# A change to a kernel

A Trainium2 kernel in Tile. Each change is traced through the code before it is run; then its result is given, and at the end why.

## The inputs

From the reference program:

~~~python
D_MODEL = 1024
BATCH = 1
SEQ = 1024
DEPTH = 2
GRID_W = 64
CTX_LEN = 256
EPS = 1e-6
ROPE_THETA = 10000.0
N_MOD = 6
GROUP_W = D_MODEL // 4
CONV_W = GROUP_W
CONV_KSIZE = 31
GLA_HEADS = GROUP_W // 64
GLA_DV = 64
GLA_DK = 32
GLA_RANK = 16
GLA_TAU = 16.0
ATT_HEADS = GROUP_W // 64
ATT_KV_HEADS = ATT_HEADS // 2
ATT_DH = 64
RET_HEADS = GROUP_W // 64
RET_DV = 64
RET_DK = 32
CHUNK = 64
Q_BLOCK = 128
D_FF = 4 * D_MODEL
IN_SPLITS = (CONV_W, CONV_W,
             GLA_HEADS * GLA_DK, GLA_HEADS * GLA_DK, GLA_HEADS * GLA_DV, GLA_HEADS * GLA_DV, GLA_RANK,
             ATT_HEADS * ATT_DH, ATT_KV_HEADS * ATT_DH, ATT_KV_HEADS * ATT_DH,
             RET_HEADS * RET_DK, RET_HEADS * RET_DK, RET_HEADS * RET_DV, RET_HEADS * RET_DV)
P_IN = sum(IN_SPLITS)
MIX_W = CONV_W + GLA_HEADS * GLA_DV + ATT_HEADS * ATT_DH + RET_HEADS * RET_DV
kernel_name = 'hybrid_parallel_groups_prefix_ctx_dit'
_first_inputs = setup_inputs
_narrow_inputs = setup_inputs
~~~

The reference program's inputs, by name, type and shape:

~~~text
x: float32 [1, 1024, 1024]
c: float32 [1, 1024]
ctx: float32 [1, 256, 1024]
c_ctx: float32 [1024]
w_mod: float32 [2, 1024, 6144]
b_mod: float32 [2, 6144]
norm1_g: float32 [2, 1024]
norm2_g: float32 [2, 1024]
w_in: float32 [2, 1024, 2576]
conv_w_dw: float32 [2, 31, 256]
conv_b_dw: float32 [2, 256]
conv_ln_g: float32 [2, 256]
conv_ln_b: float32 [2, 256]
conv_w_pw: float32 [2, 256, 256]
conv_b_pw: float32 [2, 256]
gla_w_a_f: float32 [2, 16, 128]
gla_b_a_f: float32 [2, 128]
gla_w_a_b: float32 [2, 16, 128]
gla_b_a_b: float32 [2, 128]
gla_norm_g: float32 [2, 4, 64]
att_q_norm_g: float32 [2, 64]
att_k_norm_g: float32 [2, 64]
ret_norm_g: float32 [2, 4, 64]
w_out: float32 [2, 1024, 1024]
w_up: float32 [2, 1024, 4096]
w_down: float32 [2, 4096, 1024]
final_norm_g: float32 [1024]
~~~

## The kernel

This version passes the check below. Parts that the changes do not touch are left out, as marked.

~~~python
from contextlib import ExitStack
import numpy as np
import concourse.bass as bass
import concourse.tile as tile
from concourse import mybir
F32 = mybir.dt.float32
F32R = mybir.dt.float32r
I32 = mybir.dt.int32
AF = mybir.ActivationFunctionType
ALU = mybir.AluOpType
AX = mybir.AxisListType
D = 1024
KD = 8
NCTX = 256
NLAT = 1024
NT = NCTX + NLAT
NTILE = NT // 128
CT = NCTX // 128
FF = 4096
P_IN = 2576
EPS = 1e-6
FC = 256
SLAB = 1056
TOK = [(0, 256), (256, 512), (768, 512)]
C_CONV, C_GLA, C_GLAZ, C_GATE_R, C_ATT, C_RET, C_GATE_G = 0, 512, 1280, 1024, 1296, 1808, 2320
def _consts():
    p = np.arange(128)
    parts = {}
    parts["ident"] = np.eye(128)
    same = (p[:, None] // 64) == (p[None, :] // 64)
# ... lines 31 to 40 left out
    hp = lg[p // 32][:, None]
# ... lines 42 to 48 left out
    for nm, hd in (("ret", 32), ("att", 64)):
# ... lines 50 to 58 left out
    return np.ascontiguousarray(np.concatenate(list(parts.values()), axis=1).astype(np.float32)), off
CST, OFF = _consts()
VROWS = {}
# ... lines 62 to 64 left out
    VROWS[_n] = (_o, _c)
# ... lines 66 to 71 left out
    def get(self, name, side="left", bufs=1, **kw):
        cm = self.tc.tile_pool(name=name, bufs=bufs, side=side, **kw)
        self.open[name] = cm
        return cm.__enter__()
    def close(self, *names):
        for n in names:
            self.open.pop(n).__exit__(None, None, None)
def build(tc, a, cst, out, dbg=None):
    nc = tc.nc
    pools = Pools(tc)
    PS = bass.MemoryType.PSUM
    dbg = dbg or {}
    cpool = pools.get("cpool")
# ... lines 85 to 87 left out
    def bank():
        return psp.tile([128, 512], F32, tag="bank", name="bank")
# ... lines 90 to 94 left out
    ones = cpool.tile([128, 128], F32, name="ones")
    nc.gpsimd.memset(ones, 1.0)
    eps = cpool.tile([128, 1], F32, name="eps")
    nc.gpsimd.memset(eps, EPS)
    xdram = dram.tile([128, KD, NT], F32, name="xdram")
# ... lines 100 to 112 stand in the diff
            mm(ps, lh, rh, i == 0, False)
            mm(ps, lh, rl, False, False)
            mm(ps, ll, rh, False, i == n - 1)
    W = {}
# ... lines 117 to 121 left out
    def load_slab(src, k, n):
        st = W["p"].tile([128, SLAB], F32, tag="wst", name="wst", bufs=W["st"])
        if isinstance(src, list):
            o = 0
            v = st[:, :k * n].rearrange("p (k n) -> p k n", k=k)
            for s, w in src:
                nc.sync.dma_start(out=v[:, :, o:o + w], in_=s)
                o += w
        else:
            nc.sync.dma_start(out=st[:, :k * n].rearrange("p (k n) -> p k n", k=k), in_=src)
        hi = W["p"].tile([128, SLAB], F32R, tag="whi", name="whi")
        lo = W["p"].tile([128, SLAB], F32R, tag="wlo", name="wlo")
        split(hi[:, :k * n], lo[:, :k * n], st[:, :k * n])
        return (hi[:, :k * n].rearrange("p (k n) -> p k n", k=k), lo[:, :k * n].rearrange("p (k n) -> p k n", k=k))
    vecs = []
# ... lines 137 to 143 stand in the diff
    with tc.tile_pool(name="init", bufs=2) as ip:
        r = ip.tile([16, 128], F32, tag="rc", name="rc")
        nc.sync.dma_start(out=r[0:8, :], in_=a["c"].rearrange("o (k p) -> (o k) p", p=128))
# ... lines 147 to 153 stand in the diff
                src = a[n] if n == "final_norm_g" else a[n][l]
                if n in ("gla_norm_g", "ret_norm_g"):
                    src = src.rearrange("(c h) d -> c (h d)", c=2)
# ... lines 157 to 170 left out
            nc.sync.dma_start(out=wa[l][16:17, 128:256], in_=a["gla_b_a_b"][l:l + 1, :])
    def vec(l, name, i=0):
        o, _ = VROWS[name]
# ... lines 174 to 192 stand in the diff
                                    vec(l, ("norm1_g", "norm2_g")[which], k), op0=ALU.add, op1=ALU.mult)
    def act_tiles():
        r = []
        for t, (o, n) in enumerate(TOK):
            hi = actp.tile([128, KD, n], F32R, tag=f"ahi{t}", name=f"ahi{t}")
            lo = actp.tile([128, KD, n], F32R, tag=f"alo{t}", name=f"alo{t}")
            r.append((hi, lo))
        return r
    def rstd_bcast(pool, xt, n):
        acc = pool.tile([128, 512], F32, tag="nacc", name="nacc", bufs=1)
        nc.scalar.activation(acc[:, :n], xt[:, 0, :], AF.Square)
# ... lines 204 to 214 stand in the diff
        seg = 1 if t == 0 else 0
        r = rstd_bcast(pool, xt, n)
        hi, lo = dst
        for k in range(KD):
            s = pool.tile([128, 512], F32, tag="nsq", name="nsq", bufs=2)
            nc.vector.scalar_tensor_tensor(s[:, :n], xt[:, k, :], msc1[l][:, which, k, seg:seg + 1], r[:, :n],
                                           op0=ALU.mult, op1=ALU.mult)
            sh = mod(l, 3 * which, k, seg)
            nc.scalar.activation(hi[:, k, :], s[:, :n], AF.Identity, bias=sh)
            nc.vector.scalar_tensor_tensor(lo[:, k, :], s[:, :n], sh, hi[:, k, :].bitcast(F32),
                                           op0=ALU.add, op1=ALU.subtract)
    def new_x():
# ... lines 227 to 264 stand in the diff
        convp = pools.get("convp")
        u = convp.tile([128, 2, 1325], F32, name="u")
        for half in range(2):
# ... lines 268 to 294 stand in the diff
            uo = 15 if t == 0 else o + 30
# ... lines 296 to 321 stand in the diff
            yv = yacc[:, half, c_lo:c_lo + wtot]
            for tap in range(31):
                uv = u[:, half, c_lo + tap:c_lo + tap + wtot]
                wv = wdw[l][:, 2 * tap + half:2 * tap + half + 1]
                if tap == 0:
# ... lines 327 to 343 stand in the diff
                nc.sync.dma_start(out=attraw[i, :, 256:512], in_=st[:, 256:512])
            else:
# ... lines 346 to 352 stand in the diff
            t = 0 if i < 2 else (1 if i < 6 else 2)
            return y[t], i * 128 - TOK[t][0]
        mp = pools.get("mp", side="right", bufs=2)
        mc = {}
        for nm in ("maskf", "maskb", "tri", "ind", "retm", "blk", "retqf", "retqb", "retkd", "retdec", "cosret", "sinret"):
# ... lines 358 to 362 left out
        abuf = {}
        for nm in ("f", "b"):
            for j in range(2):
# ... lines 366 to 411 stand in the diff
                    mm3(b[:, 0:256], [(whi[:, k, ds], wlo[:, k, ds], shi[:, k, :], slo[:, k, :]) for k in range(2)])
                    hi, lo = y[t]
                    bp = vec(l, "conv_b_pw", d)
# ... lines 415 to 420 stand in the diff
            if first:
                src = part
# ... lines 423 to 440 stand in the diff
            (hi, lo), c0 = ytile(i)
            split(hi[:, yblk:yblk + 2, c0:c0 + 128], lo[:, yblk:yblk + 2, c0:c0 + 128], gt)
        def hs(h_):
            return slice(32 * h_, 32 * h_ + 32)
        def gla1(i):
            need_o = not (last and i < CT)
            rawt = glaraw[:, i, :]
            q, k, v, z = rawt[:, 0:128], rawt[:, 128:256], rawt[:, 256:512], rawt[:, 512:528]
            b = bank()
            tr(b[0:16, 0:128], z)
# ... lines 451 to 490 stand in the diff
                    tr(b[:, 256 + d_ * 128:256 + (d_ + 1) * 128], en[:, d_, :])
# ... lines 492 to 523 stand in the diff
                bo = bank()
                qe = mp.tile([128, 4, 128], F32, tag="gqeb", name="gqe2")
                nc.gpsimd.tensor_tensor(qe, gq[:, i, :][:, None, :].to_broadcast([128, 4, 128]), blkb, op=ALU.mult)
            for c in (1, 0):
                cs = slice(64 * c, 64 * c + 64)
                zero = first and c == 1
                if need_o and not zero:
                    for h_ in range(4):
                        mm(bo[cs, h_ * 64:(h_ + 1) * 64], qe[:, h_, cs], gsb, True, True)
# ... lines 533 to 553 stand in the diff
                sb = mc["sinret"][:, j * 16:(j + 1) * 16][:, None, None, :].to_broadcast([128, 8, 2, 16])
                nc.vector.tensor_tensor(t1, xv, cb, op=ALU.mult)
                nc.gpsimd.tensor_tensor(t2, xv, sb, op=ALU.mult)
                rv = rp.rearrange("p (h t d) -> p h t d", t=2, d=16)
                nc.vector.tensor_tensor(rv[:, :, 0, :], t1[:, :, 0, :], t2[:, :, 1, :], op=ALU.subtract)
# ... lines 559 to 574 stand in the diff
                tr(b[:, 128:256], k)
                kt = mp.tile([128, 128], F32, tag="rkt", name="rkt")
                nc.scalar.copy(kt, b[:, 128:256])
                nc.scalar.copy(rq[:, i, :], b[:, 0:128])
# ... lines 579 to 588 stand in the diff
                    mm(bo[:, os_], am[:, h_ * 128:(h_ + 1) * 128], v[:, os_], True, i == 0)
                    if i > 0:
# ... lines 591 to 599 stand in the diff
                bo = bank()
                if not first:
                    qe = mp.tile([128, 4, 128], F32, tag="rqe", name="rqe2")
                    nc.gpsimd.tensor_tensor(qe, rq[:, i, :][:, None, :].to_broadcast([128, 4, 128]),
                                            mc["retqb"].rearrange("p (h c) -> p h c", h=4), op=ALU.mult)
# ... lines 605 to 629 stand in the diff
        nc.sync.dma_start(out=sina.rearrange("p a b -> p (a b)"), in_=cslice("sinatt"))
        gain = ap_.tile([128, 6, 64], F32, name="gain", bufs=1)
        for h_ in range(6):
            src = a["att_q_norm_g" if h_ < 4 else "att_k_norm_g"][l:l + 1, :]
# ... lines 634 to 643 left out
        def att_prep(i):
# ... lines 645 to 650 left out
            xv = rw.rearrange("p (h d) -> p h d", d=64)[:, h0:6, :]
            sq = ap_.tile([128, 6, 64], F32, tag="asq", name="asq")
# ... lines 653 to 660 stand in the diff
                j = i - CT
                t1 = ap_.tile([128, 6, 2, 32], F32, tag="at1", name="at1")
                t2 = ap_.tile([128, 6, 2, 32], F32, tag="at2", name="at2")
# ... lines 664 to 710 left out
        def att_main(t, h_):
# ... lines 712 to 721 left out
            for j in kts:
                js = slice(j * 128, (j + 1) * 128)
                bs = bank()
# ... lines 725 to 750 stand in the diff
                o, n = TOK[t]
                nc.sync.dma_start(out=dbg["y"][0][:, :, o:o + n], in_=y[t][0].bitcast(F32))
                nc.sync.dma_start(out=dbg["y"][1][:, :, o:o + n], in_=y[t][1].bitcast(F32))
        open_w()
        xp, xt = new_x()
# ... lines 756 to 759 left out
        np_ = pools.get("nrm")
# ... lines 761 to 776 left out
        hp = pools.get("hp", bufs=2)
# ... lines 778 to 799 left out
        def down(c, t):
# ... lines 801 to 805 left out
            for d in range(8):
                ds = slice(d * 128, (d + 1) * 128)
# ... lines 808 to 818 stand in the diff
                o, n = TOK[t]
# ... lines 820 to 825 stand in the diff
                if t > 0:
                    nc.sync.dma_start(out=xdram[:, :, TOK[t][0]:TOK[t][0] + TOK[t][1]], in_=xt[t])
            pools.close("nrm", "xp")
# ... lines 829 to 869 left out
~~~

## The check

Each version is built for the chip and then run in the instruction-level simulator with its race detector on. The run must end, and the outputs must be finite and agree with the reference within bounds. A version can fail by a data race, a semaphore race, a deadlock, NaN or inf, wrong values, a read of memory that it has not written, or a refusal by the build. The simulator fills memory that was never written with NaN and refuses most reads of bytes that still belong to an earlier tile. Tile gives a tile its slot at its first write; tiles of one tag take their slots in the order in which the code first writes them, while other ready work may be reordered; a deadlock over slots is found when the kernel is built.

## Change 1, to the kernel above

~~~diff
--- before.py
+++ after.py
@@ -100,13 +100,28 @@
     attraw = dram.tile([NTILE, 128, 512], F32, name="attraw")
     retraw = dram.tile([NTILE, 128, 512], F32, name="retraw")
     gatedr = dram.tile([128, 4, NT], F32, name="gatedr")
+    sets = {"silu": "silu_and_others", "exp": "natural_log_exp_and_others"}
+    cur = {"set": None, "users": [], "load": None}
+    def act(out_, in_, func, want=None, **kw):
+        if want is not None and want != cur["set"]:
+            ld = nc.scalar.preload_act_table_set(sets[want]).ins
+            for u_ in cur["users"]:
+                after_(ld, u_)
+            cur.update(set=want, users=[], load=ld)
+        i_ = nc.scalar.activation(out_, in_, func, **kw).ins
+        if want is not None:
+            after_(i_, cur["load"])
+            cur["users"].append(i_)
+    def after_(after, before):
+        tc.add_manual_dep(after, before.name, mybir.DependencyInfo(mybir.DependencyClass.NoSync, mybir.DependencyReason.DATA),
+                          reason="table")
     def split(hi, lo, src):
         nc.scalar.copy(hi, src)
         nc.vector.tensor_tensor(lo, src, hi.bitcast(F32), op=ALU.subtract)
     def tr(ps, src, n=128):
         nc.tensor.transpose(ps, src, ident[:n, :n])
-    def mm(ps, lhsT, rhs, start, stop, free=False):
-        nc.tensor.matmul(ps, lhsT=lhsT, rhs=rhs, start=start, stop=stop, skip_group_check=free)
+    def mm(ps, lhsT, rhs, start, stop):
+        nc.tensor.matmul(ps, lhsT=lhsT, rhs=rhs, start=start, stop=stop)
     def mm3(ps, pairs):
         n = len(pairs)
         for i, (lh, ll, rh, rl) in enumerate(pairs):
@@ -137,7 +152,8 @@
     for l in range(2):
         vecs.append(cpool.tile([128, NV], F32, name=f"vec{l}"))
     wdw = [cpool.tile([128, 62], F32, name=f"wdw{l}") for l in range(2)]
-    scT = cpool.tile([128, KD, 2], F32, name="scT")
+    scT = cpool.tile([128, KD, 32], F32, name="scT")
+    nc.vector.memset(scT, 0.0)
     wa = [cpool.tile([17, 256], F32, name=f"wa{l}") for l in range(2)]
     mods = [cpool.tile([128, 48, 2], F32, name=f"mods{l}") for l in range(2)]
     msc1 = [cpool.tile([128, 2, KD, 2], F32, name=f"msc{l}") for l in range(2)]
@@ -147,7 +163,7 @@
         nc.sync.dma_start(out=r[8:16, :], in_=a["c_ctx"].rearrange("(k p) -> k p", p=128))
         b = bank()
         tr(b[:, 0:16], r, 16)
-        nc.scalar.activation(scT.rearrange("p k c -> p c k"), b[:, 0:16].rearrange("p (c k) -> p c k", c=2), AF.Silu)
+        act(scT[:, :, 0:2].rearrange("p k c -> p c k"), b[:, 0:16].rearrange("p (c k) -> p c k", c=2), AF.Silu, "silu")
         for l in range(2):
             r = ip.tile([NV, 128], F32, tag="rv", name="rv")
             for n, (o, c) in VROWS.items():
@@ -174,19 +190,45 @@
         return vecs[l][:, o + i:o + i + 1]
     def mod(l, which, k, seg):
         return mods[l][:, which * 8 + k, seg:seg + 1]
-    def emit_mods(l, pool, js, width=2):
-        wm = a["w_mod"][l].rearrange("(k p) n -> p k n", p=128)
-        for j0 in js:
-            st = pool.tile([128, KD, 128 * width], F32, tag="wm", name="wm", bufs=3)
-            nc.sync.dma_start(out=st, in_=wm[:, :, j0 * 128:(j0 + width) * 128])
-            b = bank()
-            for j in range(width):
+    def emit_mods(l, pool, parts):
+        o, _ = VROWS["b_mod"]
+        for p in parts:
+            for hf in range(2):
+                acc = bank()
                 for k in range(KD):
-                    mm(b[:, 2 * j:2 * j + 2], st[:, k, j * 128:(j + 1) * 128], scT[:, k, :], k == 0, k == KD - 1)
-            o, _ = VROWS["b_mod"]
-            nc.vector.tensor_tensor(
-                mods[l][:, j0:j0 + width, :], b[:, 0:2 * width].rearrange("p (j c) -> p j c", c=2),
-                vecs[l][:, o + j0:o + j0 + width].unsqueeze(2).to_broadcast([128, width, 2]), op=ALU.add)
+                    st = pool.tile([128, 4, 256], F32, tag="wm", name="wm", bufs=2)
+                    src = a["w_mod"][l][k * 128:(k + 1) * 128, p * 2048:(p + 1) * 2048].rearrange("r (q n) -> r q n", q=4)
+                    nc.gpsimd.dma_start(out=st, in_=src[:, :, hf * 256:(hf + 1) * 256])
+                    for q in range(4):
+                        mm(acc[32 * q:32 * q + 32, 0:256], scT[:, k, :], st[:, q, :], k == 0, k == KD - 1)
+                    yield
+                ev = pool.tile([128, 256], F32, tag="wme", name="wme", bufs=1)
+                nc.vector.tensor_copy(ev, acc[:, 0:256])
+                b = bank()
+                for j in range(2):
+                    tr(b[:, j * 128:(j + 1) * 128], ev[:, j * 128:(j + 1) * 128])
+                mv = mods[l][:, p * 16:(p + 1) * 16, :].rearrange("p (q f j) c -> p q f j c", q=4, f=2)[:, :, hf]
+                bv = vecs[l][:, o + p * 16:o + (p + 1) * 16].rearrange("p (q f j) -> p q f j", q=4, f=2)[:, :, hf]
+                nc.vector.tensor_tensor(mv, b[:, 0:256].rearrange("p (j q x) -> p q j x", j=2, q=4)[:, :, :, 0:2],
+                                        bv.unsqueeze(3).to_broadcast([128, 4, 2, 2]), op=ALU.add)
+                yield
+    def run(gens, width):
+        gens = iter(gens)
+        live = []
+        for g in gens:
+            live.append(g)
+            if len(live) == width:
+                break
+        while live:
+            for g in list(live):
+                if next(g, run) is run:
+                    live.remove(g)
+                    n_ = next(gens, None)
+                    if n_ is not None:
+                        live.append(n_)
+    def step(g, n_=1):
+        for _ in range(n_):
+            next(g, None)
     def emit_msc(l, which):
         for k in range(KD):
             nc.vector.tensor_scalar(msc1[l][:, which, k, :], mods[l][:, (1 + 3 * which) * 8 + k, :], 1.0,
@@ -204,11 +246,11 @@
         for k in range(1, KD):
             s = pool.tile([128, 512], F32, tag="nsq", name="nsq", bufs=2)
             nc.scalar.activation(s[:, :n], xt[:, k, :], AF.Square)
-            nc.vector.tensor_tensor(acc[:, :n], acc[:, :n], s[:, :n], op=ALU.add)
+            nc.gpsimd.tensor_tensor(acc[:, :n], acc[:, :n], s[:, :n], op=ALU.add)
         b = bank()
         mm(b[:, :n], ones, acc[:, :n], True, True)
-        nc.scalar.activation(acc[:, :n], b[:, :n], AF.Ln, bias=eps, scale=1.0 / D)
-        nc.scalar.activation(acc[:, :n], acc[:, :n], AF.Exp, scale=-0.5)
+        act(acc[:, :n], b[:, :n], AF.Ln, "exp", bias=eps, scale=1.0 / D)
+        act(acc[:, :n], acc[:, :n], AF.Exp, "exp", scale=-0.5)
         return acc
     def norm_mod(l, which, pool, xt, t, dst):
         n = TOK[t][1]
@@ -227,38 +269,68 @@
         xp = pools.get("xp")
         return xp, [xp.tile([128, KD, n], F32, name=f"x{t}") for t, (o, n) in enumerate(TOK)]
     open_w()
+    sg = pools.get("sg", side="right", bufs=2)
     xp, xt = new_x()
     np_ = pools.get("nrm")
-    with tc.tile_pool(name="xin", bufs=2, side="right") as xin:
-        emit_mods(0, xin, range(0, 16), width=1)
-        emit_msc(0, 0)
-        for i in range(NTILE):
-            src = a["ctx"][0, i * 128:(i + 1) * 128, :] if i < CT else a["x"][0, (i - CT) * 128:(i - CT + 1) * 128, :]
-            xi = xin.tile([128, D], F32, tag="xi", name="xi")
-            nc.sync.dma_start(out=xi, in_=src)
-            t = 0 if i < 2 else (1 if i < 6 else 2)
-            c0 = i * 128 - TOK[t][0]
-            for g in range(2):
-                b = bank()
-                for j in range(4):
-                    tr(b[:, j * 128:(j + 1) * 128], xi[:, (4 * g + j) * 128:(4 * g + j + 1) * 128])
-                dst = xt[t][:, 4 * g:4 * g + 4, c0:c0 + 128]
-                srcb = b.rearrange("p (j c) -> p j c", j=4)
-                if g:
-                    nc.scalar.copy(dst, srcb)
-                else:
-                    nc.vector.tensor_copy(dst, srcb)
-        h = act_tiles()
-        for t in range(3):
-            norm_mod(0, 0, np_, xt[t], t, h[t])
-            nc.sync.dma_start(out=xdram[:, :, TOK[t][0]:TOK[t][0] + TOK[t][1]], in_=xt[t])
-        emit_mods(0, xin, range(16, 48), width=1)
-        emit_msc(0, 1)
-    pools.close("nrm", "xp")
+    xin = pools.get("xin", side="right", bufs=2)
+    mg = emit_mods(0, sg, [0])
+    for i in range(NTILE):
+        src = a["ctx"][0, i * 128:(i + 1) * 128, :] if i < CT else a["x"][0, (i - CT) * 128:(i - CT + 1) * 128, :]
+        step(mg, 2)
+        t = 0 if i < 2 else (1 if i < 6 else 2)
+        c0 = i * 128 - TOK[t][0]
+        for g in range(2):
+            xi = xin.tile([128, 512], F32, tag="xi", name="xi", bufs=2)
+            nc.sync.dma_start(out=xi, in_=src[:, g * 512:(g + 1) * 512])
+            b = bank()
+            for j in range(4):
+                tr(b[:, j * 128:(j + 1) * 128], xi[:, j * 128:(j + 1) * 128])
+            dst = xt[t][:, 4 * g:4 * g + 4, c0:c0 + 128]
+            srcb = b.rearrange("p (j c) -> p j c", j=4)
+            if g:
+                nc.scalar.copy(dst, srcb)
+            else:
+                nc.vector.tensor_copy(dst, srcb)
+    step(mg, 20)
+    emit_msc(0, 0)
+    h = act_tiles()
+    for t in range(3):
+        norm_mod(0, 0, np_, xt[t], t, h[t])
+        nc.sync.dma_start(out=xdram[:, :, TOK[t][0]:TOK[t][0] + TOK[t][1]], in_=xt[t])
+    pools.close("xin", "nrm", "xp")
     for l in range(2):
         last = l == 1
         tts = [1, 2] if last else [0, 1, 2]
         w_in = a["w_in"][l].rearrange("(k p) n -> p k n", p=128)
+        def granule(pieces, width):
+            sl = []
+            for q in range(4):
+                srcs = [(w_in[:, 2 * q:2 * q + 2, c0:c0 + w], w) for c0, w in pieces]
+                sl.append(load_slab(srcs, 2, width))
+            return sl
+        def colA(sl, c0, t):
+            b = bank()
+            n = TOK[t][1]
+            hi, lo = h[t]
+            mm3(b[:, :n], [(sl[k // 2][0][:, k % 2, c0:c0 + 128], sl[k // 2][1][:, k % 2, c0:c0 + 128], hi[:, k, :], lo[:, k, :])
+                           for k in range(KD)])
+            return b
+        def tokB(sl, c0, w, i):
+            b = bank()
+            t = 0 if i < 2 else (1 if i < 6 else 2)
+            r0 = i * 128 - TOK[t][0]
+            hi, lo = h[t]
+            mm3(b[:, :w], [(hi[:, k, r0:r0 + 128], lo[:, k, r0:r0 + 128], sl[k // 2][0][:, k % 2, c0:c0 + w],
+                            sl[k // 2][1][:, k % 2, c0:c0 + w]) for k in range(KD)])
+            return b
+        sl = granule([(C_GATE_R, 256), (C_GATE_G, 256)], 512)
+        for t in tts:
+            o, n = TOK[t]
+            for j in range(4):
+                b = colA(sl, j * 128, t)
+                st = sg.tile([128, 512], F32, tag="gst", name="gst")
+                act(st[:, :n], b[:, :n], AF.Silu, "silu")
+                nc.sync.dma_start(out=gatedr[:, j, o:o + n], in_=st[:, :n])
         rawp = pools.get("rawp")
         yacc = rawp.tile([128, 2, 1295], F32, name="yacc")
         glaraw = rawp.tile([128, NTILE, 528], F32, name="glaraw")
@@ -268,27 +340,6 @@
             nc.gpsimd.memset(u[:, half, 0:15], 0.0)
             nc.gpsimd.memset(u[:, half, 271:286], 0.0)
             nc.gpsimd.memset(u[:, half, 1310:1325], 0.0)
-        def granule(pieces, width):
-            sl = []
-            for q in range(4):
-                srcs = [(w_in[:, 2 * q:2 * q + 2, c0:c0 + w], w) for c0, w in pieces]
-                sl.append(load_slab(srcs, 2, width))
-            return sl
-        def colA(sl, c0, t):
-            b = bank()
-            n = TOK[t][1]
-            hi, lo = h[t]
-            mm3(b[:, :n], [(sl[k // 2][0][:, k % 2, c0:c0 + 128], sl[k // 2][1][:, k % 2, c0:c0 + 128], hi[:, k, :], lo[:, k, :])
-                           for k in range(KD)])
-            return b
-        def tokB(sl, c0, w, i):
-            b = bank()
-            t = 0 if i < 2 else (1 if i < 6 else 2)
-            r0 = i * 128 - TOK[t][0]
-            hi, lo = h[t]
-            mm3(b[:, :w], [(hi[:, k, r0:r0 + 128], lo[:, k, r0:r0 + 128], sl[k // 2][0][:, k % 2, c0:c0 + w],
-                            sl[k // 2][1][:, k % 2, c0:c0 + w]) for k in range(KD)])
-            return b
         sl = granule([(C_CONV, 512)], 512)
         for t in tts:
             o, n = TOK[t]
@@ -296,26 +347,17 @@
             for half in range(2):
                 bg = colA(sl, 256 + half * 128, t)
                 th = convp.tile([128, 512], F32, tag="th", name="th", bufs=2)
-                nc.scalar.activation(th[:, :n], bg[:, :n], AF.Tanh, scale=0.5)
+                act(th[:, :n], bg[:, :n], AF.Tanh, "silu", scale=0.5)
                 ba = colA(sl, half * 128, t)
                 nc.vector.scalar_tensor_tensor(u[:, half, uo:uo + n], th[:, :n], 1.0, ba[:, :n], op0=ALU.add, op1=ALU.mult)
+        mg = emit_mods(0, sg, [1, 2] if l == 0 else [])
         sl = granule([(C_GLA, 512), (C_GLAZ, 16)], 528)
         for i in range(NTILE):
+            step(mg, 2)
             b = tokB(sl, 0, 264, i)
             nc.scalar.copy(glaraw[:, i, 0:264], b[:, 0:264])
             b = tokB(sl, 264, 264, i)
             nc.vector.tensor_copy(glaraw[:, i, 264:528], b[:, 0:264])
-        sl = granule([(C_RET, 512)], 512)
-        for i in range(NTILE):
-            st = convp.tile([128, 512], F32, tag="rst", name="rst", bufs=2)
-            if last and i < CT:
-                b = tokB(sl, 128, 384, i)
-                nc.vector.tensor_copy(st[:, 128:512], b[:, 0:384])
-                nc.sync.dma_start(out=retraw[i, :, 128:512], in_=st[:, 128:512])
-            else:
-                b = tokB(sl, 0, 512, i)
-                nc.vector.tensor_copy(st, b)
-                nc.sync.dma_start(out=retraw[i], in_=st)
         c_lo = 271 if last else 0
         wtot = 1024 if last else 1295
         for half in range(2):
@@ -327,17 +369,43 @@
                     nc.vector.tensor_scalar(yv, uv, wv, vec(l, "conv_b_dw", half), op0=ALU.mult, op1=ALU.add)
                 else:
                     nc.vector.scalar_tensor_tensor(yv, uv, wv, yv, op0=ALU.mult, op1=ALU.add)
-        sl = granule([(C_GATE_R, 256), (C_GATE_G, 256)], 512)
+        sl = granule([(C_RET, 512)], 512)
+        for i in range(NTILE):
+            step(mg, 2)
+            st = sg.tile([128, 512], F32, tag="rst", name="rst")
+            if last and i < CT:
+                b = tokB(sl, 128, 384, i)
+                nc.vector.tensor_copy(st[:, 128:512], b[:, 0:384])
+                nc.sync.dma_start(out=retraw[i, :, 128:512], in_=st[:, 128:512])
+            else:
+                b = tokB(sl, 0, 512, i)
+                nc.vector.tensor_copy(st, b)
+                nc.sync.dma_start(out=retraw[i], in_=st)
+        def ycv(t, hf):
+            yo = 0 if t == 0 else TOK[t][0] + 15
+            return yacc[:, hf, yo:yo + TOK[t][1]]
         for t in tts:
             o, n = TOK[t]
-            for j in range(4):
-                b = colA(sl, j * 128, t)
-                st = convp.tile([128, 512], F32, tag="gst", name="gst", bufs=2)
-                nc.scalar.activation(st[:, :n], b[:, :n], AF.Silu)
-                nc.sync.dma_start(out=gatedr[:, j, o:o + n], in_=st[:, :n])
+            b = bank()
+            for hf in range(2):
+                mm(b[:, :n], ones, ycv(t, hf), hf == 0, hf == 1)
+            b2 = bank()
+            for hf in range(2):
+                nc.vector.scalar_tensor_tensor(ycv(t, hf), b[:, :n], -1.0 / 256, ycv(t, hf), op0=ALU.mult, op1=ALU.add)
+                sq = convp.tile([128, 512], F32, tag="th", name="csq", bufs=2)
+                nc.scalar.activation(sq[:, :n], ycv(t, hf), AF.Square)
+                mm(b2[:, :n], ones, sq[:, :n], hf == 0, hf == 1)
+            r = convp.tile([128, 512], F32, tag="th", name="crs", bufs=2)
+            act(r[:, :n], b2[:, :n], AF.Ln, "exp", bias=eps, scale=1.0 / 256)
+            act(r[:, :n], r[:, :n], AF.Exp, "exp", scale=-0.5)
+            for hf in range(2):
+                nc.vector.tensor_tensor(ycv(t, hf), ycv(t, hf), r[:, :n], op=ALU.mult)
+        for t in tts:
+            for hf in range(2):
+                act(ycv(t, hf), ycv(t, hf), AF.Silu, "silu", bias=vec(l, "conv_ln_b", hf), scale=vec(l, "conv_ln_g", hf))
         sl = granule([(C_ATT, 512)], 512)
         for i in range(NTILE):
-            st = convp.tile([128, 512], F32, tag="rst", name="rst", bufs=2)
+            st = sg.tile([128, 512], F32, tag="rst", name="rst")
             if last and i < CT:
                 b = tokB(sl, 256, 256, i)
                 nc.scalar.copy(st[:, 256:512], b[:, 0:256])
@@ -346,7 +414,9 @@
                 b = tokB(sl, 0, 512, i)
                 nc.scalar.copy(st, b)
                 nc.sync.dma_start(out=attraw[i], in_=st)
-        pools.close("convp")
+        if l == 0:
+            emit_msc(0, 1)
+        pools.close("convp", "sg")
         close_w()
         y = act_tiles()
         def ytile(i):
@@ -366,46 +436,26 @@
                 abuf[nm, j] = mp.tile([128, 512], F32, name=f"ab{nm}{j}", bufs=1)
                 nc.gpsimd.memset(abuf[nm, j], 0.0)
         gq = mp.tile([128, NTILE, 128], F32, name="gq", bufs=1)
-        gkv = mp.tile([128, NTILE, 2, 64], F32, name="gkv", bufs=1)
+        gkv = mp.tile([128, NTILE, 2, 128], F32, name="gkv", bufs=1)
         gdec = mp.tile([128, NTILE, 2, 2], F32, name="gdec", bufs=1)
         gsf = mp.tile([128, 64], F32, name="gsf", bufs=1)
         gsb = mp.tile([128, 64], F32, name="gsb", bufs=1)
         rq = mp.tile([128, NTILE, 128], F32, name="rq", bufs=1)
-        rkv = mp.tile([128, NTILE, 64], F32, name="rkv", bufs=1)
+        rkv = mp.tile([128, NTILE, 128], F32, name="rkv", bufs=1)
         rsf = mp.tile([128, 64], F32, name="rsf", bufs=1)
         rsb = mp.tile([128, 64], F32, name="rsb", bufs=1)
         def conv_tail():
-            pieces = [(t, c) for t in tts for c in range(0, TOK[t][1], 256)]
-            def yv(t, c, hf):
-                yo = c + (0 if t == 0 else TOK[t][0] + 15)
-                return yacc[:, hf, yo:yo + 256]
-            for t, c in pieces:
-                b = bank()
-                for hf in range(2):
-                    mm(b[:, 0:256], ones, yv(t, c, hf), hf == 0, hf == 1)
-                b2 = bank()
-                for hf in range(2):
-                    nc.vector.scalar_tensor_tensor(yv(t, c, hf), b[:, 0:256], -1.0 / 256, yv(t, c, hf), op0=ALU.mult, op1=ALU.add)
-                    sq = mp.tile([128, 256], F32, tag="csq", name="csq", bufs=2)
-                    nc.scalar.activation(sq, yv(t, c, hf), AF.Square)
-                    mm(b2[:, 0:256], ones, sq, hf == 0, hf == 1)
-                r = mp.tile([128, 256], F32, tag="crs", name="crs", bufs=1)
-                nc.scalar.activation(r, b2[:, 0:256], AF.Ln, bias=eps, scale=1.0 / 256)
-                nc.scalar.activation(r, r, AF.Exp, scale=-0.5)
-                for hf in range(2):
-                    nc.vector.tensor_tensor(yv(t, c, hf), yv(t, c, hf), r, op=ALU.mult)
-            st = mp.tile([128, 2, 256], F32, tag="wpw", name="wpw", bufs=1)
+            st = mp.tile([128, 2, 256], F32, tag="gex", name="wpw")
             nc.sync.dma_start(out=st, in_=a["conv_w_pw"][l].rearrange("(k p) n -> p k n", p=128))
             whi = mp.tile([128, 2, 256], F32R, tag="wpwh", name="wpwh", bufs=1)
             wlo = mp.tile([128, 2, 256], F32R, tag="wpwl", name="wpwl", bufs=1)
             split(whi, wlo, st)
-            for t, c in pieces:
+            for t, c in [(t, c) for t in tts for c in range(0, TOK[t][1], 256)]:
                 shi = mp.tile([128, 2, 256], F32R, tag="gqef", name="shi")
                 slo = mp.tile([128, 2, 256], F32R, tag="gqeb", name="slo")
                 for hf in range(2):
-                    v_ = yv(t, c, hf)
-                    nc.scalar.activation(v_, v_, AF.Silu, bias=vec(l, "conv_ln_b", hf), scale=vec(l, "conv_ln_g", hf))
-                    split(shi[:, hf, :], slo[:, hf, :], v_)
+                    split(shi[:, hf, :], slo[:, hf, :], ycv(t, hf)[:, c:c + 256])
+                yield
                 for d in range(2):
                     b = bank()
                     ds = slice(d * 128, (d + 1) * 128)
@@ -415,6 +465,7 @@
                     nc.scalar.activation(hi[:, d, c:c + 256], b[:, 0:256], AF.Identity, bias=bp)
                     nc.vector.scalar_tensor_tensor(lo[:, d, c:c + 256], b[:, 0:256], bp, hi[:, d, c:c + 256].bitcast(F32),
                                                    op0=ALU.add, op1=ALU.subtract)
+                yield
         def finish(o_ps, part, first, i, norm_name, gate0, yblk):
             os_ = mp.tile([128, 4, 64], F32, tag="gla", name="fo")
             of = os_.rearrange("p h d -> p (h d)")
@@ -423,18 +474,23 @@
             else:
                 nc.vector.tensor_tensor(of, o_ps, part, op=ALU.add)
                 src = of
+            yield
             sq = mp.tile([128, 4, 64], F32, tag="gen", name="fsq")
             nc.scalar.activation(sq.rearrange("p h d -> p (h d)"), src, AF.Square)
             ss = mp.tile([128, 4], F32, tag="fss", name="fss")
             nc.vector.tensor_reduce(ss, sq, axis=AX.X, op=ALU.add)
-            nc.scalar.activation(ss, ss, AF.Ln, bias=eps, scale=1.0 / 64)
-            nc.scalar.activation(ss, ss, AF.Exp, scale=-0.5)
+            yield
+            act(ss, ss, AF.Ln, "exp", bias=eps, scale=1.0 / 64)
+            act(ss, ss, AF.Exp, "exp", scale=-0.5)
+            yield
             nc.vector.tensor_tensor(os_, src.rearrange("p (h d) -> p h d", h=4), ss.unsqueeze(2).to_broadcast([128, 4, 64]), op=ALU.mult)
+            yield
             b = bank()
             for hf in range(2):
                 tr(b[:, hf * 128:(hf + 1) * 128], of[:, hf * 128:(hf + 1) * 128])
             gt = mp.tile([128, 2, 128], F32, tag="gke", name="fg")
             nc.sync.dma_start(out=gt, in_=gatedr[:, gate0:gate0 + 2, i * 128:(i + 1) * 128])
+            yield
             for hf in range(2):
                 nc.vector.scalar_tensor_tensor(gt[:, hf, :], b[:, hf * 128:(hf + 1) * 128], vec(l, norm_name, hf), gt[:, hf, :],
                                                op0=ALU.mult, op1=ALU.mult)
@@ -451,40 +507,46 @@
             zt = mp.tile([17, 128], F32, tag="zt", name="zt")
             nc.gpsimd.memset(zt, 1.0)
             nc.scalar.copy(zt[0:16, :], b[0:16, 0:128])
+            yield
             b = bank()
             mm(b[:, 0:256], zt, wa[l], True, True)
+            yield
             ab = mp.tile([128, 256], F32, tag="gab", name="gab")
             nc.scalar.activation(ab, b[:, 0:256], AF.Abs)
-            nc.scalar.activation(ab, ab, AF.Exp, scale=-1.0)
-            nc.scalar.activation(ab, ab, AF.Ln, bias=1.0)
+            act(ab, ab, AF.Exp, "exp", scale=-1.0)
+            act(ab, ab, AF.Ln, "exp", bias=1.0)
             la = mp.tile([128, 256], F32, tag="gla", name="gla")
             nc.vector.scalar_tensor_tensor(la, b[:, 0:256], 0.0, ab, op0=ALU.min, op1=ALU.subtract)
-            b = bank()
-            for j in range(4):
-                mm(b[:, j * 128:(j + 1) * 128], mc["tri"][:, j * 128:(j + 1) * 128], la[:, (j // 2) * 128:(j // 2) * 128 + 128], True, True)
+            yield
             bd = bank()
             for d_ in range(2):
                 mm(bd[:, 2 * d_:2 * d_ + 2], la[:, d_ * 128:(d_ + 1) * 128], mc["ind"], True, True)
-            nc.scalar.activation(gdec[:, i, :, :].rearrange("p a b -> p (a b)"), bd[:, 0:4], AF.Exp)
+            act(gdec[:, i, :, :].rearrange("p a b -> p (a b)"), bd[:, 0:4], AF.Exp, "exp")
+            b = bank()
+            for j in range(4):
+                mm(b[:, j * 128:(j + 1) * 128], mc["tri"][:, j * 128:(j + 1) * 128], la[:, (j // 2) * 128:(j // 2) * 128 + 128], True, True)
+            yield
             ex = mp.tile([128, 4, 128], F32, tag="gex", name="gex")
-            nc.scalar.activation(ex.rearrange("p a b -> p (a b)"), b, AF.Exp)
+            act(ex.rearrange("p a b -> p (a b)"), b, AF.Exp, "exp")
             en = mp.tile([128, 2, 128], F32, tag="gen", name="gen")
             b4 = b.rearrange("p (a b) -> p a b", a=4)
             if need_o:
-                nc.scalar.activation(en, b4[:, 0:4:2, :], AF.Exp, scale=-1.0)
+                act(en, b4[:, 0:4:2, :], AF.Exp, "exp", scale=-1.0)
             ke = mp.tile([128, 2, 128], F32, tag="gke", name="gke")
             nc.vector.tensor_tensor(ke, ex[:, 1:4:2, :], k[:, None, :].to_broadcast([128, 2, 128]), op=ALU.mult)
-            bk = [bank(), bank()]
+            yield
             for c in range(2):
                 cs = slice(64 * c, 64 * c + 64)
+                bk = bank()
                 for d_ in range(2):
                     for h_ in range(4):
-                        mm(bk[c][hs(h_), d_ * 64:d_ * 64 + 64], ke[cs, d_, hs(h_)], v[cs, h_ * 64:(h_ + 1) * 64], True, True)
-                nc.scalar.copy(gkv[:, i, c, :], bk[c][:, 64:128])
+                        mm(bk[hs(h_), d_ * 64:d_ * 64 + 64], ke[cs, d_, hs(h_)], v[cs, h_ * 64:(h_ + 1) * 64], True, True)
+                nc.scalar.copy(gkv[:, i, c, :], bk[:, 0:128])
             if need_o:
                 qd = mp.tile([128, 2, 128], F32, tag="gqd", name="gqd")
                 nc.vector.tensor_tensor(qd, ex[:, 0:4:2, :], q[:, None, :].to_broadcast([128, 2, 128]), op=ALU.mult)
                 nc.vector.tensor_tensor(en, en, k[:, None, :].to_broadcast([128, 2, 128]), op=ALU.mult)
+                yield
                 b = bank()
                 for d_ in range(2):
                     tr(b[:, d_ * 128:(d_ + 1) * 128], qd[:, d_, :])
@@ -492,32 +554,38 @@
                 kt = mp.tile([128, 2, 128], F32, tag="gkt", name="gkt")
                 nc.scalar.copy(kt, b[:, 256:512].rearrange("p (a b) -> p a b", a=2))
                 nc.scalar.copy(gq[:, i, :], b[:, 128:256])
+                qes = []
                 for d_, nm in ((0, "f"), (1, "b")):
                     qe = mp.tile([128, 4, 128], F32, tag="gqe" + nm, name="gqe" + nm)
                     nc.vector.tensor_tensor(qe, b[:, d_ * 128:(d_ + 1) * 128][:, None, :].to_broadcast([128, 4, 128]), blkb, op=ALU.mult)
-                    if d_ == 0:
-                        qef = qe
+                    qes.append(qe)
+                qef = qes[0]
+                for d_, nm in ((0, "f"), (1, "b")):
+                    yield
                     bs = bank()
-                    mm(bs, kt[:, d_, :], qe.rearrange("p h c -> p (h c)"), True, True)
+                    mm(bs, kt[:, d_, :], qes[d_].rearrange("p h c -> p (h c)"), True, True)
                     nc.vector.copy_predicated(abuf[nm, i % 2].rearrange("p (h c) -> p h c", h=4), (maskf, maskb)[d_],
                                               bs.rearrange("p (h c) -> p h c", h=4))
+                yield
                 bo = bank()
             for c in range(2):
                 cs = slice(64 * c, 64 * c + 64)
                 if need_o:
+                    zero = i == 0 and c == 0
                     for h_ in range(4):
                         os_ = slice(h_ * 64, (h_ + 1) * 64)
-                        if c == 0:
-                            mm(bo[:, os_], abuf["f", i % 2][:, h_ * 128:(h_ + 1) * 128], v[:, os_], h_ == 0, False, True)
-                            mm(bo[:, os_], abuf["b", i % 2][:, h_ * 128:(h_ + 1) * 128], v[:, os_], False, False, True)
-                        if i > 0 or c > 0:
-                            mm(bo[cs, os_], qef[:, h_, cs], gsf, False, h_ == 3, True)
+                        ac = slice(h_ * 128 + 64 * c, h_ * 128 + 64 * c + 64)
+                        mm(bo[cs, os_], abuf["f", i % 2][:, ac], v[:, os_], True, False)
+                        mm(bo[cs, os_], abuf["b", i % 2][:, ac], v[:, os_], False, zero)
+                        if not zero:
+                            mm(bo[cs, os_], qef[:, h_, cs], gsf, False, True)
                 if i == 0 and c == 0:
-                    nc.vector.tensor_copy(gsf, bk[c][:, 0:64])
+                    nc.vector.tensor_copy(gsf, gkv[:, i, c, 0:64])
                 else:
-                    nc.vector.scalar_tensor_tensor(gsf, gsf, gdec[:, i, 0, c:c + 1], bk[c][:, 0:64], op0=ALU.mult, op1=ALU.add)
+                    nc.vector.scalar_tensor_tensor(gsf, gsf, gdec[:, i, 0, c:c + 1], gkv[:, i, c, 0:64], op0=ALU.mult, op1=ALU.add)
             if need_o:
                 nc.scalar.copy(rawt[:, 0:256], bo[:, 0:256])
+            yield
         def gla2(i, first):
             need_o = not (last and i < CT)
             if need_o:
@@ -533,21 +601,22 @@
                 if zero:
                     if need_o:
                         nc.vector.memset(bo[cs, 0:256], 0.0)
-                    nc.vector.tensor_copy(gsb, gkv[:, i, c, :])
+                    nc.vector.tensor_copy(gsb, gkv[:, i, c, 64:128])
                 else:
-                    nc.vector.scalar_tensor_tensor(gsb, gsb, gdec[:, i, 1, c:c + 1], gkv[:, i, c, :], op0=ALU.mult, op1=ALU.add)
+                    nc.vector.scalar_tensor_tensor(gsb, gsb, gdec[:, i, 1, c:c + 1], gkv[:, i, c, 64:128], op0=ALU.mult, op1=ALU.add)
             if need_o:
-                finish(bo[:, 0:256], glaraw[:, i, 0:256], False, i, "gla_norm_g", 0, 2)
+                yield from finish(bo[:, 0:256], glaraw[:, i, 0:256], False, i, "gla_norm_g", 0, 2)
         def ret1(i):
             need_o = not (last and i < CT)
             rawt = mp.tile([128, 512], F32, tag="rraw", name="rraw", bufs=2)
             c0 = 0 if need_o else 128
             nc.sync.dma_start(out=rawt[:, c0:], in_=retraw[i, :, c0:])
             v = rawt[:, 256:512]
+            yield
             if i >= CT:
                 rp = mp.tile([128, 256], F32, tag="rrp", name="rrp")
-                t1 = mp.tile([128, 8, 2, 16], F32, tag="rt1", name="rt1")
-                t2 = mp.tile([128, 8, 2, 16], F32, tag="rt2", name="rt2")
+                t1 = mp.tile([128, 8, 2, 16], F32, tag="rt1", name="rt1", bufs=1)
+                t2 = mp.tile([128, 8, 2, 16], F32, tag="rt2", name="rt2", bufs=1)
                 xv = rawt[:, 0:256].rearrange("p (h t d) -> p h t d", t=2, d=16)
                 j = i - CT
                 cb = mc["cosret"][:, j * 16:(j + 1) * 16][:, None, None, :].to_broadcast([128, 8, 2, 16])
@@ -559,16 +628,19 @@
                 nc.vector.tensor_tensor(rv[:, :, 1, :], t1[:, :, 1, :], t2[:, :, 0, :], op=ALU.add)
             else:
                 rp = rawt
+            yield
             q, k = rp[:, 0:128], rp[:, 128:256]
             kd = mp.tile([128, 2, 4, 32], F32, tag="rkd", name="rkd")
             for d_ in range(2):
                 nc.vector.tensor_tensor(kd[:, d_], k.rearrange("p (h d) -> p h d", h=4),
                                         mc["retkd"][:, 4 * d_:4 * d_ + 4].unsqueeze(2).to_broadcast([128, 4, 32]), op=ALU.mult)
+            yield
             bk = bank()
             for d_ in range(2):
                 for h_ in range(4):
                     mm(bk[hs(h_), d_ * 64:(d_ + 1) * 64], kd[:, d_, h_, :], v[:, h_ * 64:(h_ + 1) * 64], True, True)
-            nc.scalar.copy(rkv[:, i, :], bk[:, 64:128])
+            nc.scalar.copy(rkv[:, i, :], bk[:, 0:128])
+            yield
             if need_o:
                 b = bank()
                 tr(b[:, 0:128], q)
@@ -579,10 +651,12 @@
                 qe = mp.tile([128, 4, 128], F32, tag="rqe", name="rqe")
                 nc.vector.tensor_tensor(qe, b[:, 0:128][:, None, :].to_broadcast([128, 4, 128]),
                                         mc["retqf"].rearrange("p (h c) -> p h c", h=4), op=ALU.mult)
+                yield
                 bs = bank()
                 mm(bs, kt, qe.rearrange("p h c -> p (h c)"), True, True)
                 am = mp.tile([128, 512], F32, tag="ram", name="ram", bufs=1)
                 nc.vector.tensor_tensor(am, bs, mc["retm"], op=ALU.mult)
+                yield
                 bo = bank()
                 for h_ in range(4):
                     os_ = slice(h_ * 64, (h_ + 1) * 64)
@@ -591,9 +665,9 @@
                         mm(bo[:, os_], qe[:, h_, :], rsf, False, True)
                 nc.scalar.copy(glaraw[:, i, 256:512], bo[:, 0:256])
             if i == 0:
-                nc.vector.tensor_copy(rsf, bk[:, 0:64])
+                nc.vector.tensor_copy(rsf, rkv[:, i, 0:64])
             else:
-                nc.vector.scalar_tensor_tensor(rsf, rsf, mc["retdec"], bk[:, 0:64], op0=ALU.mult, op1=ALU.add)
+                nc.vector.scalar_tensor_tensor(rsf, rsf, mc["retdec"], rkv[:, i, 0:64], op0=ALU.mult, op1=ALU.add)
         def ret2(i, first):
             need_o = not (last and i < CT)
             if need_o:
@@ -605,25 +679,21 @@
                     for h_ in range(4):
                         mm(bo[:, h_ * 64:(h_ + 1) * 64], qe[:, h_, :], rsb, True, True)
             if first:
-                nc.vector.tensor_copy(rsb, rkv[:, i, :])
+                nc.vector.tensor_copy(rsb, rkv[:, i, 64:128])
             else:
-                nc.vector.scalar_tensor_tensor(rsb, rsb, mc["retdec"], rkv[:, i, :], op0=ALU.mult, op1=ALU.add)
+                nc.vector.scalar_tensor_tensor(rsb, rsb, mc["retdec"], rkv[:, i, 64:128], op0=ALU.mult, op1=ALU.add)
             if need_o:
-                finish(bo[:, 0:256], glaraw[:, i, 256:512], first, i, "ret_norm_g", 2, 6)
-        conv_tail()
+                yield from finish(bo[:, 0:256], glaraw[:, i, 256:512], first, i, "ret_norm_g", 2, 6)
+        gens = [conv_tail()]
         for i in range(NTILE):
-            gla1(i)
-            ret1(i)
-        order = list(range(CT - 1, -1, -1)) + list(range(NTILE - 1, CT - 1, -1))
-        for n_, i in enumerate(order):
-            gla2(i, n_ == 0)
-            ret2(i, n_ == 0)
+            gens += [gla1(i), ret1(i)]
+        run(gens, 5)
+        gens = []
+        for n_, i in enumerate(list(range(CT - 1, -1, -1)) + list(range(NTILE - 1, CT - 1, -1))):
+            gens += [gla2(i, n_ == 0), ret2(i, n_ == 0)]
+        run(gens, 4)
         pools.close("mp", "rawp")
         ap_ = pools.get("ap", bufs=2)
-        if not last:
-            emit_mods(1, ap_, range(0, 48, 1), width=1)
-            emit_msc(1, 0)
-            emit_msc(1, 1)
         cosa = ap_.tile([128, 8, 32], F32, name="cosa", bufs=1)
         sina = ap_.tile([128, 8, 32], F32, name="sina", bufs=1)
         nc.sync.dma_start(out=cosa.rearrange("p a b -> p (a b)"), in_=cslice("cosatt"))
@@ -653,8 +723,15 @@
             nc.scalar.activation(sq[:, h0:6, :], xv, AF.Square)
             ss = ap_.tile([128, 6], F32, tag="ass", name="ass")
             nc.vector.tensor_reduce(ss[:, h0:6], sq[:, h0:6, :], axis=AX.X, op=ALU.add)
-            nc.scalar.activation(ss[:, h0:6], ss[:, h0:6], AF.Ln, bias=eps, scale=1.0 / 64)
-            nc.scalar.activation(ss[:, h0:6], ss[:, h0:6], AF.Exp, scale=-0.5)
+            rs = ap_.tile([128, 6], F32, tag="ars", name="ars")
+            r2 = ap_.tile([128, 6], F32, tag="ar2", name="ar2")
+            act(rs[:, h0:6], ss[:, h0:6], AF.Ln, "exp", bias=eps, scale=1.0 / 64)
+            act(rs[:, h0:6], rs[:, h0:6], AF.Exp, "exp", scale=-0.5)
+            nc.vector.tensor_scalar(ss[:, h0:6], ss[:, h0:6], 1.0 / 64, EPS, op0=ALU.mult, op1=ALU.add)
+            nc.vector.tensor_tensor(r2[:, h0:6], rs[:, h0:6], rs[:, h0:6], op=ALU.mult)
+            nc.vector.tensor_tensor(r2[:, h0:6], r2[:, h0:6], ss[:, h0:6], op=ALU.mult)
+            nc.vector.tensor_scalar(r2[:, h0:6], r2[:, h0:6], -0.5, 1.5, op0=ALU.mult, op1=ALU.add)
+            nc.vector.tensor_tensor(ss[:, h0:6], rs[:, h0:6], r2[:, h0:6], op=ALU.mult)
             nc.vector.tensor_tensor(xv, xv, ss[:, h0:6].unsqueeze(2).to_broadcast([128, nh, 64]), op=ALU.mult)
             nc.vector.tensor_tensor(xv, xv, gain[:, h0:6, :], op=ALU.mult)
             if i >= CT:
@@ -725,26 +802,30 @@
                 mm(bs[:, :n], ka[:, kv, js], qa[:, h_, o:o + n], True, False)
                 mm(bs[:, :n], kb[:, kv, js], qb[:, :n], False, True)
                 p = ap_.tile([128, 512], F32, tag="aP", name="aP", bufs=4)
-                nc.scalar.activation(p[:, :n], bs[:, :n], AF.Exp, scale=0.125)
+                act(p[:, :n], bs[:, :n], AF.Exp, "exp", scale=0.125)
                 mm(bo[:, :n], ve[:, j, kv, vo:vo + 128], p[:, :n], j == 0, j == kts[-1])
             r0 = 0 if h_ % 2 == 0 else 64
             s0 = 64 - r0
             rc = ap_.tile([128, 512], F32, tag="arc", name="arc", bufs=2)
-            nc.scalar.activation(rc[r0:r0 + 64, :n], bo[s0:s0 + 64, :n], AF.Ln)
-            nc.scalar.activation(rc[r0:r0 + 64, :n], rc[r0:r0 + 64, :n], AF.Exp, scale=-1.0)
+            act(rc[r0:r0 + 64, :n], bo[s0:s0 + 64, :n], AF.Ln, "exp")
+            act(rc[r0:r0 + 64, :n], rc[r0:r0 + 64, :n], AF.Exp, "exp", scale=-1.0)
             nc.vector.tensor_tensor(rc[r0:r0 + 64, :n], bo[r0:r0 + 64, :n], rc[r0:r0 + 64, :n], op=ALU.mult)
             hi, lo = y[t]
             blk = 4 + h_ // 2
             split(hi[r0:r0 + 64, blk, :], lo[r0:r0 + 64, blk, :], rc[r0:r0 + 64, :n])
         for i in range(NTILE):
             att_prep(i)
-        for t in tts:
+        def maxes(t, h_):
             o, n = TOK[t]
-            for h_ in range(4):
-                for j in range(n // 128):
-                    att_max(o // 128 + j, h_)
-            for h_ in range(4):
-                att_main(t, h_)
+            for j in range(n // 128):
+                att_max(o // 128 + j, h_)
+        seq = [(t, h_) for t in tts for h_ in range(4)]
+        for n_ in range(2):
+            maxes(*seq[n_])
+        for n_, u_ in enumerate(seq):
+            att_main(*u_)
+            if n_ + 2 < len(seq):
+                maxes(*seq[n_ + 2])
         pools.close("ap")
         if "y" in dbg and dbg.get("l", 0) == l:
             for t in tts:
@@ -808,11 +889,16 @@
                 b = bank()
                 mm3(b[:, :n], [(wd[c][f][0][:, 0, ds], wd[c][f][1][:, 0, ds], hh[:, f, :n], hl[:, f, :n]) for f in range(NF)])
                 nc.vector.scalar_tensor_tensor(xt[t][:, d, :], b[:, :n], mod(l, 5, d, seg), xt[t][:, d, :], op0=ALU.mult, op1=ALU.add)
+        mg = emit_mods(1, hp, [0, 1, 2] if not last else [])
         up(*units[0])
         for i, u_ in enumerate(units):
+            step(mg, 2)
             if i + 1 < len(units):
                 up(*units[i + 1])
             down(*u_)
+        if not last:
+            emit_msc(1, 0)
+            emit_msc(1, 1)
         pools.close("hp")
         if "x" in dbg and dbg.get("l", 0) == l:
             for t in tts:
@@ -820,6 +906,7 @@
                 nc.sync.dma_start(out=dbg["x"][:, :, o:o + n], in_=xt[t])
         np_ = pools.get("nrm")
         if not last:
+            sg = pools.get("sg", side="right", bufs=2)
             h = act_tiles()
             for t in range(3):
                 norm_mod(1, 0, np_, xt[t], t, h[t])
~~~

### Trace

1. Hunks in order.
- a. `act`, `after_`: table preloads with NoSync edges; `mm` loses `free`.
- b. `scT` becomes [128, 8, 32], zeroed; Silu writes columns 0:2.
- c. `emit_mods` becomes a generator: tags `wm` (bufs 2), `wme`, banks `acc`, `b`; `run` and `step` added.
- d. `rstd_bcast` add moves to GpSimd.
- e. Pool `sg`; `xi` halved; `step(mg, 2)` per tile, then `step(mg, 20)`.
- f. Gate granule moves first (`gst` in `sg`); `mg` for parts [1, 2] stepped in the GLA and RET loops; conv norm moves up on tag `th`; `emit_msc(0, 1)`.
- g. `gkv`, `rkv` widen to 128; `wpw` joins tag `gex`; mixers become generators, `run(gens, 5)` and `run(gens, 4)`.
- h. Newton step in `att_prep`; `maxes` interleaved.
- i. `emit_mods(1, hp, [0, 1, 2])` stepped per MLP unit; `sg` reopened.

2. Index check of `emit_mods`. A `w_mod` column is p·2048 + q·512 + hf·256 + j·128 + r, so its block is p·16 + q·4 + hf·2 + j. `(q f j)` with q=4, f=2 gives the same block. `acc` row 32q+c is transposed to `b` column j·128 + 32q + c, which `(j q x)` and `0:2` select. All 128 rows of `acc[:, 0:256]` are written because `scT` has 32 columns, 30 of them zero. The four groups sit in four quadrants of one bank; the Trainium skill (PSUM — Partial Sum Buffer) states that groups in different quadrants are independent. The indices agree.

3. Step counts. A part has 2·(8+1) = 18 yields. Part 0 gets 20 + 20 steps. Parts [1, 2] need 36 and get 20 + 20, before `emit_msc(0, 1)`. Layer 1 needs 54: `FF/FC` = 16 chunks times 3 token tiles suggests 48 units, 96 steps; the definition of `units` is left out. `mods[1]` is complete if there are at least 27 units.

4. Slot of `acc`. It stays live across 8 yields while `tokB` takes 2 banks per trip, 8 banks in four trips. Those banks are each released by their own copy, which does not depend on `acc`, so holding one slot makes no cycle. The `bufs` of `psp` is left out; PSUM has 8 banks.

5. Conv norm on tag `th` (2 slots): `csq` 0 and `csq` 1 are released by their `mm(b2...)`, and `crs` is written from `b2` after both. The next `csq` takes the other slot. No cycle arises. `ycv(1)` is 271:783 and `ycv(2)` is 783:1295, inside what the tap loop writes when `c_lo = 271`.

6. `run(gens, 5)` by hand. Segments: `conv_tail` 10 yields in layer 0 (5 pieces); `gla1` with `need_o` 10 yields; `ret1` 6 yields, removed on its 7th call. A replacement starts the round after a removal.
- Round 1: conv, g0, r0, g1, r1 start. Round 7: r0, r1 end; g2, r2 start in round 8.
- Round 11: conv, g0, g1 removed; g3, r3, g4 start in round 12. List: g2, r2, g3, r3, g4.
- Round 14: r2 ends; r4 starts in round 15.
- g2 runs segment s in round 7+s; g3 and g4 run segment s in round 11+s.

7. Does program order of the states hold? `gsf` is updated in segment 10: g0, g1 in round 10 in list order, g2 in 17, g3 then g4 in 21. `rsf` is updated in segment 7: rounds 7, 7, 14, 18, 21. The order is right so far. `abuf[nm, i % 2]`: g3 and g4 differ in parity; g2 writes in rounds 15–16 and reads in 17, g4 writes in 19. No overlap.

8. Tags with 2 slots in rounds 1–11.
- `gqef`: conv writes `shi` in odd rounds and its last readers, the `mm3`, are in the next even round. g0 and g1 write `qe` in segment 7 (transposes, `kt`, `qes`): segments are 1 zt, 2 mm, 3 la, 4 tri, 5 ex, 6 bk/qd, 7 qes, 8 and 9 bs, 10 bo.
- Round 7, in list order: conv writes `shi` (piece 4), g0 writes `qe` f, g1 writes `qe` f. That is three tiles of `gqef` for 2 slots. g1's write waits for `shi` to be released, by the round-8 `mm3`, which comes later in the code.
- Can that `mm3` run first? It needs `shi`, `slo`, `whi`, `wlo` and a tile of tag `bank`. Tiles of one tag are first written in code order, so all earlier banks must be first written. Those include g1's round-7 `b` and r1's `bo`; neither first write needs g1's `qe`. With free slots the `mm3` runs and `shi` is released. The same holds for `gqeb`.

9. Round 9: conv writes `shi` (piece 5). The two slots hold g0's and g1's `qef`, whose last readers are `mm(bo[cs, os_], qef[:, h_, cs], gsf, False, True)` in segment 10, round 10.
- `shi` therefore waits for g0's round-10 matmuls into `bo = bank()`.
- Round 10 code order: conv first, with `b = bank()` and `mm3(b[:, 0:256], ... shi ...)`, then g0's `bo = bank()`.
- Conv's `b` is first written by a matmul that reads `shi`. g0's `bo` is a later tile of tag `bank`, so its first write follows that of conv's `b`.
- Does g0 read `qef` in round 10? At i = 0, `zero` holds only for c = 0; c = 1 reads `qef[:, h_, cs]`. g1 reads it for both c. Both slots are held until a `bo` is written.
- The cycle: `shi` needs a `gqef` slot; the slot needs `bo` of g0; `bo` needs conv's `b` written first; `b` needs `shi`. `mp` is opened with `bufs=2` and neither `shi` nor `qe` overrides it. The cycle is closed on every schedule.

10. Count of conv's rounds, checked again: call 1 runs the weight load and the split of piece 1; call 2 its matmuls; pieces are (0,0), (1,0), (1,256), (2,0), (2,256), so splits fall in rounds 1, 3, 5, 7, 9 and matmuls in 2 to 10. `gla1` yields after `zt`, the `wa` matmul, `la`, `tri`, `ke`, `en`: six, so `qes` is segment 7; the two loop yields and the one before `bo = bank()` put `bo` in segment 10. Step 9 stands.

11. Remaining places. The GpSimd add in `rstd_bcast` uses SBUF operands only. `gkv[:, i, c, 0:64]` is written by `nc.scalar.copy(gkv[:, i, c, :], bk[:, 0:128])` in segment 6, before its read in segment 10. The `bo[cs, os_]` groups open and close per head. The Newton step computes rs·(1.5 − 0.5·x·rs²), which is correct. `mp` grows by 5120 + 2560 bytes for `gkv` and `rkv` and loses 7 KiB in `csq`, `crs`, `wpw`, `rt1`, `rt2` less one: 2048 + 1024 + 2048 + 2048 = 7168, net +512 bytes; the total cannot be formed. `sg` is closed together with `convp`, and its space beside `xp` cannot be summed either.

12. Weighing. A refusal for space is possible but not shown by the printed lines. The slot cycle of step 9, between tag `gqef` and tag `bank` in rounds 9–10 of layer 0, follows from code order alone and is met when the kernel is built. The forecast is a deadlock over slots.

Verdict before the run: it deadlocks (chance of passing: 8 in 100).

### Result

The version deadlocked.

~~~text
DeadlockException: Deadlock detected!
Tile rraw_3477 (needed by I-3478, InstDMACopy from kernel.py::613) is waiting for a slot of tag 'rraw' (without tag= or offset=, a tile's tag is its name) of pool 'mp' (bufs=2); all of that tag's slots are held by rraw_3223, rraw_3363.
Tile shi_3225 (needed by I-3227, InstTensorCopy from kernel.py::119) is waiting for a slot of tag 'gqef' of pool 'mp' (bufs=2); all of that tag's slots are held by gqef_3160, gqef_3179.
Tile zt_3651 (needed by I-3652, InstMemset from kernel.py::508) is waiting for a slot of tag 'zt' (without tag= or offset=, a tile's tag is its name) of pool 'mp' (bufs=2); all of that tag's slots are held by zt_3360, zt_3367.
If the tiles on a line above must be live at the same time, raise bufs= for their tag or give some of them another tag.
  line 953, in kernel: with tile.TileContext(nc) as tc:
~~~

## Trying a fix

Step 9: `shi_3225` waits on `gqef_3160` and `gqef_3179`; `rraw` and `zt` queue behind. Printed siblings: `first` writes `finish`'s `gla` tile late, inverting `gla` against `bank` order; `ret1` overwrites GLA's `v` before segment 10. Delaying `ret1` requires width 4, keeping two `gla1` live.

~~~diff
--- before.py
+++ after.py
@@ -456,5 +456,4 @@
                 for hf in range(2):
                     split(shi[:, hf, :], slo[:, hf, :], ycv(t, hf)[:, c:c + 256])
-                yield
                 for d in range(2):
                     b = bank()
@@ -471,5 +470,6 @@
             of = os_.rearrange("p h d -> p (h d)")
             if first:
-                src = part
+                nc.vector.tensor_copy(of, part)
+                src = of
             else:
                 nc.vector.tensor_tensor(of, o_ps, part, op=ALU.add)
@@ -609,4 +609,6 @@
         def ret1(i):
             need_o = not (last and i < CT)
+            for _ in range(4):
+                yield
             rawt = mp.tile([128, 512], F32, tag="rraw", name="rraw", bufs=2)
             c0 = 0 if need_o else 128
@@ -688,5 +690,5 @@
         for i in range(NTILE):
             gens += [gla1(i), ret1(i)]
-        run(gens, 5)
+        run(gens, 4)
         gens = []
         for n_, i in enumerate(list(range(CT - 1, -1, -1)) + list(range(NTILE - 1, CT - 1, -1))):
~~~

Conv pieces finish by round 5, before `qes` in round 7. Four leading yields put `ret1`'s write of `glaraw[:, i, 256:512]` after `gla1`'s segment 10, and in layer 0 width 4 keeps at most two `gla1` and two `ret1` live. The early copy gives `gla` and `bank` one order. No space is added. Left-out attention tags, the MLP pool's space and the unit count remain risks. Chance of passing: 56 in 100.

The patched version passed the check.

The run confirms the patched version as a whole, in the simulator, not on a chip. It isolates neither the `finish` copy nor the `ret1` delay. The patch cures the slot cycle, but gives up the yield between `split` and `mm3`, delays `ret1` by four calls and lowers the width. "requires width 4" is unproven: at width 5 the `qe` of `gla1(0)` to `gla1(4)` occupy rounds 7–10, 13–16 and 18–21, two at most. Separate tags for `shi` and `slo` would also break the cycle.

## Why change 1 failed

The deciding rule comes from the check's own text, not from a skill page: tiles of one tag are first written in code order. Before the change `conv_tail()` stood whole in the code before any `gla1(i)`, so every `shi` was read before a `qe` was written.

Two more rules follow from the printed lines, though no run tested either alone. When two tags order the tiles of the same generators differently, a cycle can close once the slots of one tag are fewer than the tiles waiting for them. With `first`, `ret2` wrote its `gla` tile only in the fourth segment of `finish`, after the next pair's, while its segment-5 `bank` came before theirs. Both slots could then be held by tiles whose release stood behind that bank.

A region reused for output must be written after its last read as input. `ret1(i)` overwrites `glaraw[:, i, 256:512]`, which `gla1(i)` still reads as `v` in segment 10. Calling `gla1(i)` whole before `ret1(i)` protected it. As generators started together, `ret1(0)` wrote in round 7 and `gla1(0)` read in round 10, and Tile keeps the order in which the code writes the accesses, so it would keep the wrong one.

On a chip. The build stops while the instructions are being ordered, so no program exists and nothing reaches a chip.

The trace in hindsight. Step 9 decided it, and step 10's recount holds.

Steps 3 and 4 rested on left-out lines (`units`, `psp`), and step 11 could not form a space total. The failing run showed only that no space refusal came before the deadlock; the patched version then passed, with the unit count and the widened tiles unchanged.

The trace missed two places in the printed code: the reuse of `v` by `ret1`, and the late first write of the `gla` tile in `finish`. Step 7 checked the order of the states but not that of `glaraw`, and the trace never walked `run(gens, 4)`. The patched version mends both, and no run shows either failing.

To carry over. When sequential Tile stages become interleaved generators, count round by round the live tiles of every tag that two stages share against its `bufs`. Where a write must wait for a slot, check whether the releasing reader stands behind that write through the code order of another tag such as `bank`. Check also every region that one stage reads and another reuses for its output.
